# A change to a kernel

A Trainium2 kernel in raw Bass. Each change is traced through the code before it is run; then its result is given, and at the end why.

## The inputs

From the reference program:

~~~python
D_MODEL = 1024
BATCH = 1
SEQ = 512
DEPTH = 1
DEC_BATCH = 1
DEC_SEQ = 64
PAST_LEN = 512
CHUNK = 64
Q_BLOCK = 128
RMS_EPS = 1e-6
SUBLN_EPS = 1e-5
ROPE_THETA = 10000.0
DA_HEADS = 8
DA_DK = 64
DA_DV = 2 * DA_DK
DA_QK_WIDTH = DA_HEADS * 2 * DA_DK
DA_V_WIDTH = DA_HEADS * DA_DV
RG_WIDTH = D_MODEL
RG_BLOCKS = 16
RG_BW = RG_WIDTH // RG_BLOCKS
RG_C = 8.0
CONV_W = 4
N_BRANCH = 2
IN_COLS = 2 * DA_QK_WIDTH + DA_V_WIDTH + 2 * RG_WIDTH + N_BRANCH * D_MODEL
SPLIT_AT = (DA_QK_WIDTH, 2 * DA_QK_WIDTH, 2 * DA_QK_WIDTH + DA_V_WIDTH,
            2 * DA_QK_WIDTH + DA_V_WIDTH + RG_WIDTH, 2 * DA_QK_WIDTH + DA_V_WIDTH + 2 * RG_WIDTH)
MEM_LEN = 256
CA_HEADS = 4
CA_DH = D_MODEL // CA_HEADS
PK_HEADS = 8
PK_DQ = 256
PK_DHALF = PK_DQ // 2
PK_NKEYS = 128
PK_EXPERTS = PK_NKEYS * PK_NKEYS
PK_TOPK = 16
PEER_BLOCK = 256
kernel_name = "hybrid_diffattn_rglru_peer_stream_step"
~~~

The reference program's inputs, by name, type and shape:

~~~text
x_prompt: float32 [1, 512, 1024]
x_sample: float32 [1, 64, 1024]
cache_attn_k: float32 [1, 1, 512, 16, 64]
cache_attn_v: float32 [1, 1, 512, 8, 128]
cache_mem_k: float32 [1, 1, 256, 4, 256]
cache_mem_v: float32 [1, 1, 256, 4, 256]
state_conv: float32 [1, 1, 3, 1024]
state_rglru: float32 [1, 1, 1024]
mem_prompt: float32 [1, 256, 1024]
g_mix: float32 [1, 1024]
w_in: float32 [1, 1024, 7168]
lam_q1: float32 [1, 64]
lam_k1: float32 [1, 64]
lam_q2: float32 [1, 64]
lam_k2: float32 [1, 64]
g_subln: float32 [1, 128]
conv_w: float32 [1, 4, 1024]
conv_b: float32 [1, 1024]
rg_wa: float32 [1, 16, 64, 64]
rg_ba: float32 [1, 1024]
rg_wx: float32 [1, 16, 64, 64]
rg_bx: float32 [1, 1024]
rg_lambda: float32 [1, 1024]
w_out: float32 [1, 1024, 1024]
g_cross: float32 [1, 1024]
g_mem: float32 [1, 1024]
w_cq: float32 [1, 1024, 1024]
w_ck: float32 [1, 1024, 1024]
w_cv: float32 [1, 1024, 1024]
w_co: float32 [1, 1024, 1024]
g_ffn: float32 [1, 1024]
w_pq: float32 [1, 1024, 2048]
pk_keys1: float32 [1, 8, 128, 128]
pk_keys2: float32 [1, 8, 128, 128]
peer_u: float32 [1, 16384, 1024]
peer_v: float32 [1, 16384, 1024]
g_final: float32 [1024]
~~~

## The kernel

This version passes the check below. Parts that the changes do not touch are left out, as marked.

~~~python
import math
import concourse.bass as bass
import numpy as np
from concourse import mybir
F32 = mybir.dt.float32
F32R = mybir.dt.float32r
U32 = mybir.dt.uint32
ALU = mybir.AluOpType
ACT = mybir.ActivationFunctionType
AX = mybir.AxisListType.X
P = 128
D = 1024
KT = D // P
NP_TOK, NS_TOK = 512, 64
NT = NP_TOK + NS_TOK
HALF = NT // 2
ROWS = [128, 128, 128, 128, 64]
T0 = [0, 128, 256, 384, 512]
TILES = len(ROWS)
HEADS, DK, DV = 8, 64, 128
LAM_INIT = 0.8 - 0.6 * math.exp(-0.3 * 0)
PAST = 512
MEM = 256
MT = MEM // P
CA_HEADS, CA_DH = 4, 256
PK_HEADS, NKEYS, TOPK = 8, 128, 16
RG_C = 8.0
CONVW = 4
RMS_EPS, SUBLN_EPS = 1e-6, 1e-5
BANK = 512
BANKS = 8
CHUNK = 512
PIECE = 4 * CHUNK
SEG = NP_TOK + CONVW - 1
XPW = SEG + CONVW - 1 + NS_TOK
CW = XPW - (CONVW - 1)
CA_ = 290
PAR_CW, PAR_CB, PAR_BA, PAR_BX, PAR_SC, PAR_H0, PAR_N = 256, 260, 261, 262, 264, 267, 272
N_CK, N_CV, N_RG, N_K, N_V, N_Q, N_OUT, N_CQ, N_CO, N_PQ = 2, 2, 8, 2, 2, 2, 2, 2, 2, 4
PRE_CHUNKS = N_CK + N_CV + N_RG + N_K + N_V + N_Q + N_OUT + N_CQ + N_CO + N_PQ
EG = 4
GROUPS = NKEYS // EG
CHUNKS = PRE_CHUNKS + 2 * GROUPS
TB = 32
TBN = NT // TB
RANK_GROUPS = 12
C_GROUPS = TBN // 2
EARLY = RANK_GROUPS + C_GROUPS + 1
LATE_PAIRS = (GROUPS - EARLY) // 2 - 1
assert EARLY % 2 == 0 and RANK_GROUPS % 2 == 0 and C_GROUPS % 2 == 1
NEG = -3.0e38
ROUND = 1.5 * 2.0 ** 23
class Steps:
    def __init__(self, eng, sem):
        self.eng, self.sem, self.n, self.i, self.per = eng, sem, 0, None, 0
    def done(self, ins):
        self.n += 1
        ins.then_inc(self.sem, 1)
        self.eng.wait_ge(self.sem, self.n if self.i is None else self.i * self.per + self.n)
    def enter(self, i, per):
        self.i, self.per, self.start = i, per, self.n
    def leave(self, times):
        assert self.n - self.start == self.per, (self.n - self.start, self.per)
        self.n, self.i = self.start + times * self.per, None
class Turns:
    def __init__(self):
        self.n, self.i, self.per = 0, None, 0
    def take(self):
        bank, value = self.n % BANKS, self.n // BANKS + 1
        self.n += 1
        return bank, value if self.i is None else self.i * (self.per // BANKS) + value
    def enter(self, i, per):
        self.i, self.per, self.start = i, per, self.n
    def leave(self, times):
        assert self.n - self.start == self.per and self.per % BANKS == 0
        self.n, self.i = self.start + times * self.per, None
def projection_turns(turns):
    first = [turns.take() for _ in range(TILES)]
    second, turning = [], []
    for i in range(TILES):
        second.append(turns.take())
        if i >= 2:
            turning.append([turns.take(), turns.take()])
    while len(turning) < TILES:
        turning.append([turns.take(), turns.take()])
    return first, second, turning
class Count:
    def __init__(self, n=0):
        self.n, self.i, self.per = n, None, 0
    def up(self, k=1):
        self.n += k
        return self.value()
    def value(self, more=0):
        v = self.n + more
        return v if self.i is None else self.i * self.per + v
    def enter(self, i, per):
        self.i, self.per, self.start = i, per, self.n
    def leave(self, times):
        assert self.n - self.start == self.per, (self.n - self.start, self.per)
        self.n, self.i = self.start + times * self.per, None
def encoder_layer(nc: bass.Bass, block, a: dict, o: dict):
    base = (nc.sbuf_base + 31) // 32 * 32
    cursor = [base]
    def put(name, shape, dt=F32, at=None):
        size = int(np.prod(shape[1:])) * 4
        where = cursor[0] if at is None else at
        t = nc.alloc_sbuf_tensor_at(name, shape, dt, offset=where)
        if at is None:
            cursor[0] += (size + 31) // 32 * 32
        return t
# ... lines 111 to 115 left out
    ident = put("ident", [P, P])
# ... lines 117 to 121 left out
        def __init__(self, start=arena):
            self.at = start
        def put(self, name, shape, dt=F32):
            size = (int(np.prod(shape[1:])) * 4 + 31) // 32 * 32
            t = nc.alloc_sbuf_tensor_at(name, shape, dt, offset=self.at)
            self.at += size
            return t
    sm = {}
    at = 0
# ... lines 131 to 140 left out
    memx = r.put("memx", [P, MT, D])
# ... lines 142 to 210 left out
    chosen = r.put("chosen", [P, TILES, 3, PK_HEADS * TOPK])
# ... lines 212 to 232 left out
    ps = nc.alloc_psum_tensor("ps", [P, BANKS * BANK], F32)
    def bank(b, n=BANK, rows=P):
        return ps[0:rows, b * BANK:b * BANK + n]
    sa_d = nc.dram_tensor("sa_scratch", (KT, P, NT), F32).ap()
    r_d = nc.dram_tensor("r_scratch", (KT, P, NT), F32).ap()
    x2_d = nc.dram_tensor("x2_scratch", (NT, D), F32).ap()
    ge_d = nc.dram_tensor("ge_scratch", ((EARLY - 1) * EG, P, NT), F32).ap()
    c_d = nc.dram_tensor("c_scratch", (TBN, P, NKEYS, TB), F32).ap()
    S = nc.alloc_semaphore
# ... lines 242 to 245 left out
    filled = [S(f"filled{b}") for b in range(BANKS)]
# ... lines 247 to 267 left out
    sa_store = [S(f"sa_store{j}") for j in range(2)]
    r_store = [S(f"r_store{j}") for j in range(2)]
    k_store = [S(f"k_store{j}") for j in range(2)]
    c_store = [S(f"c_store{j}") for j in range(2)]
    c_in = [S(f"c_in{j}") for j in range(2)]
    ge_store = [S(f"ge_store{j}") for j in range(EG)]
    ge_in = [S(f"ge_in{j}") for j in range(EG)]
    y_store = [S(f"y_store{j}") for j in range(2)]
    UNITS = [(i, h) for i in range(TILES) for h in range(HEADS)]
    KQV = [("k", 0), ("k", 1), ("v", 0), ("v", 1), ("q", 0), ("q", 1)]
    TUNITS = [(kind, c, i) for kind, c in KQV for i in range(TILES)]
    def halves(b):
        return ps[:, b * BANK:(b + 2) * BANK].rearrange("p (c n) -> p c n", n=BANK)[:, :, 0:HALF]
    @block.sync
    def _(sp):
        for j in range(2):
            sp.dma_start(raw[:, j, :], a["wts"][j]).then_inc(raw_in[j], 16)
        with sp.Fori(0, CHUNKS - 1) as i:
            for j in range(2):
                sp.wait_ge(w_ready, i * 4 + (2 * j + 2))
                sp.dma_start(raw[:, j, :], a["wts"][i * 2 + (2 + j)]).then_inc(raw_in[j], 16)
    @block.gpsimd
    def _(pool):
# ... lines 291 to 306 left out
    def _(pe):
        turns = Turns()
        pieces = Count()
        release = [0]
        def begin(ins):
            if release[0]:
                ins.then_inc(w_free, 2)
                release[0] = 0
# ... lines 315 to 318 left out
        def fill(out, terms, sem=None):
            for t, (lhs, rhs) in enumerate(terms):
                mm = pe.matmul(out, lhs, rhs, start=t == 0, stop=t == len(terms) - 1)
                if t == 0 and len(terms) > 1:
                    begin(mm)
            if sem is not None:
                mm.then_inc(sem, 1)
            return mm
        def weight(slot, k, cut):
            return wH[:, slot + k // 4, k % 4, cut], wL[:, slot + k // 4, k % 4, cut]
        def chunk(slot, groups, after=None):
            for g, (cols, terms) in enumerate(groups):
                b, value = turns.take()
                pe.wait_ge(emptied[b], value)
                for k in range(KT):
                    if g == 0 and k % 4 == 0:
                        pieces.up(2)
                        pe.wait_ge(w_ready, pieces.value())
                    for t, (lhs, rhs) in enumerate(terms(k)):
                        mm = pe.matmul(cols(b), lhs, rhs, start=k == 0 and t == 0, stop=k == KT - 1 and t == 2)
                        if k == 0 and t == 0:
                            begin(mm)
                mm.then_inc(filled[b], 1)
                if after is not None:
                    after(g)
            release[0] = 1
        def feature_chunk(slot, n_tok, n_parts):
            def make(blk, part):
                w = slice(blk * P, blk * P + P)
                t = slice(part * n_tok, (part + 1) * n_tok)
                def terms(k):
                    h, l = weight(slot, k, w)
                    return (h, actH[:, k, t]), (h, actL[:, k, t]), (l, actH[:, k, t])
                return (lambda b: bank(b, n_tok)), terms
            chunk(slot, [make(blk, part) for blk in range(4) for part in range(n_parts)])
        def token_group(slot, i, rows, t0):
            t = slice(t0, t0 + rows)
            def terms(k):
                h, l = weight(slot, k, slice(0, CHUNK))
                return (actH[:, k, t], h), (actH[:, k, t], l), (actL[:, k, t], h)
            return (lambda b: bank(b, CHUNK, rows)), terms
        def norm(n_tiles, first, rows):
            for i in range(n_tiles):
                turn_tile(i, first, rows)
        def turn_tile(i, first, rows):
            pe.wait_ge(xn_ready, first + i + 1)
            for half in range(2):
                b, value = turns.take()
                pe.wait_ge(emptied[b], value)
                for k in range(4):
                    src = xn[0:rows[i], (first + i) % 2, (half * 4 + k) * P:(half * 4 + k + 1) * P]
                    mm = pe.transpose(ps[:, b * BANK + k * rows[i]:b * BANK + (k + 1) * rows[i]], src,
                                      ident[0:rows[i], 0:rows[i]])
                    if half == 0 and k == 0:
                        begin(mm)
                mm.then_inc(filled[b], 1)
            last[0] = (b, value)
        last = [None]
        def evacuated():
            b, value = last[0]
            pe.wait_ge(emptied[b], value + 1)
# ... lines 380 to 387 left out
        def gates(s, value):
            pe.wait_ge(conv_done, value)
            for w in range(2):
                for cut in (slice(0, CA_), slice(CA_, CW)):
                    b, turn = turns.take()
                    pe.wait_ge(emptied[b], turn)
                    fill(ps[:, b * BANK:b * BANK + cut.stop - cut.start],
                         [(par[:, s, w * P:(w + 1) * P], conv[:, s, cut])], filled[b])
# ... lines 396 to 407 left out
        def turn_rotated(u):
# ... lines 409 to 413 left out
            b, value = turns.take()
            pe.wait_ge(emptied[b], value)
            for k in range(4):
                mm = pe.transpose(ps[:, b * BANK + k * ROWS[i]:b * BANK + (k + 1) * ROWS[i]],
                                  rot[0:ROWS[i], (n - 1) % 2, k * P:(k + 1) * P], ident[0:ROWS[i], 0:ROWS[i]])
                if k == 0:
                    begin(mm)
            mm.then_inc(filled[b], 1)
        u = 0
        for n, (kind, c) in enumerate(KQV):
            slot = 2 * (n % 2)
            for i in range(TILES):
                cols, terms = token_group(slot, i, ROWS[i], T0[i])
                b, value = turns.take()
                pe.wait_ge(emptied[b], value)
                for k in range(KT):
                    if i == 0 and k % 4 == 0:
                        pieces.up(2)
                        pe.wait_ge(w_ready, pieces.value())
                    for t, (lhs, rhs) in enumerate(terms(k)):
                        mm = pe.matmul(cols(b), lhs, rhs, start=k == 0 and t == 0, stop=k == KT - 1 and t == 2)
                        if k == 0 and t == 0:
                            begin(mm)
                mm.then_inc(filled[b], 1)
                if i == TILES - 1:
                    release[0] = 1
# ... lines 440 to 446 left out
        for b in range(BANKS):
            pe.wait_ge(emptied[b], (turns.n - 1 - b) // BANKS + 2)
        pe.wait_ge(mask_in, 16)
        def scores(u):
# ... lines 451 to 453 left out
            if u >= 1 and (i == TILES - 1 or u >= 2):
                pe.wait_ge(p_ready, u if i == TILES - 1 else u - 1)
            if i == TILES - 1:
                pe.wait_ge(ck_in[h % 2], 16 * (h // 2 + 1))
# ... lines 458 to 490 left out
        def weighted(u):
            i, h = UNITS[u]
            rows = ROWS[i]
            pe.wait_ge(aT_ready, u + 1)
            if h == 0 and i > 0:
                pe.wait_ge(turned_used, i)
            if i == TILES - 1:
                pe.wait_ge(cv_in[h % 2], 16 * (h // 2 + 1))
            out = ps[0:rows, 6 * BANK + h * DV:6 * BANK + (h + 1) * DV]
            cols = slice(h * DV, (h + 1) * DV)
            if i < TILES - 1:
                terms = [(aT[:, u % 2, k * P:(k + 1) * P], vtok[:, k, cols]) for k in range(i + 1)]
            else:
                terms = [(aT[:, u % 2, k * rows:(k + 1) * rows], cvv[:, h % 2, k * P:(k + 1) * P]) for k in range(PAST // P)]
                k = PAST // P
                terms.append((aT[0:rows, u % 2, k * rows:(k + 1) * rows], vtok[0:rows, TILES - 1, cols]))
            for t, (lhs, rhs) in enumerate(terms):
                mm = pe.matmul(out, lhs, rhs, start=t == 0, stop=t == len(terms) - 1)
            mm.then_inc(pv_done, 1)
        def turn_outputs(i):
            rows = ROWS[i]
            pe.wait_ge(on_ready, i + 1)
            for h in range(HEADS):
                b = 6 + h // 4
                mm = pe.transpose(ps[:, b * BANK + (h % 4) * rows:b * BANK + (h % 4 + 1) * rows],
                                  osb[0:rows, h * DV:(h + 1) * DV], ident[0:rows, 0:rows])
            mm.then_inc(yt_ready, 1)
        scores(0)
        for u, (i, h) in enumerate(UNITS):
            if u + 1 < len(UNITS):
                scores(u + 1)
            turn_probs(u)
            if h == 1 and i > 0:
                turn_outputs(i - 1)
            if u > 0:
                weighted(u - 1)
        weighted(len(UNITS) - 1)
        turn_outputs(TILES - 1)
        pe.wait_ge(ml_done, TILES)
        def project_and_norm(first):
            for c in range(2):
                chunk(2 * c, [token_group(2 * c, i, ROWS[i], T0[i]) for i in range(TILES)],
                      (lambda g: turn_tile(g - 2, first, ROWS) if g >= 2 else None) if c == 1 else None)
            for i in range(TILES - 2, TILES):
                turn_tile(i, first, ROWS)
            evacuated()
        project_and_norm(MT + TILES)
        for c in range(N_CQ):
            feature_chunk(2 * c, HALF, 2)
        for b in range(BANKS):
            pe.wait_ge(emptied[b], (turns.n - 1 - b) // BANKS + 2)
        pe.wait_ge(mem_in, 64)
        def cross_scores(i):
            rows, src = ROWS[i], i // (TILES - 1)
            if i >= 2:
                pe.wait_ge(ce_ready, i - 1)
            for h in range(CA_HEADS):
                out = ps[0:rows, 2 * (i % 2) * BANK + h * MEM:2 * (i % 2) * BANK + (h + 1) * MEM]
                mm = fill(out, [(qcT[:, 2 * h + k, T0[i]:T0[i] + rows], mkT[:, src, 2 * h + k, :]) for k in range(2)])
            mm.then_inc(cs_ready, 1)
# ... lines 551 to 579 left out
        for b in range(BANKS):
            pe.wait_ge(emptied[b], (turns.n - 1 - b) // BANKS + 2)
        pe.wait_ge(keys_in, 16)
        for i in range(TILES):
# ... lines 584 to 590 left out
        pe.wait_ge(ssb_ready, TILES)
        def up(slot, gelus, between=None):
            for e in range(EG):
                b = 2 * (e % 2)
                pe.wait_ge(ge_ready, gelus(e))
                for part in range(2):
                    t = slice(part * HALF, (part + 1) * HALF)
                    for k in range(KT):
                        if e == 0 and part == 0 and k % 4 == 0:
                            pieces.up(2)
                            pe.wait_ge(w_ready, pieces.value())
                        h, l = weight(slot, k, slice(e * P, (e + 1) * P))
                        for w, (lhs, rhs) in enumerate(((h, actH[:, k, t]), (h, actL[:, k, t]), (l, actH[:, k, t]))):
                            mm = pe.matmul(bank(b + part, HALF), lhs, rhs, start=k == 0 and w == 0,
                                           stop=k == KT - 1 and w == 2)
                            if k == 0 and w == 0 and part == 0 and e == 0:
                                begin(mm)
                    if part == 1:
                        mm.then_inc(u_done, 1)
                    if between is not None:
                        between(2 * e + part)
            release[0] = 1
        with pe.Fori(0, RANK_GROUPS // 2) as i:
            pieces.enter(i, 8)
            for s in range(2):
                up(2 * s, lambda e: i * (2 * EG) + (EG * s + e + 1))
            pieces.leave(RANK_GROUPS // 2)
        pe.wait_ge(chosen_ready, 1)
        for i in range(TILES):
            if i >= 4:
                pe.wait_ge(chT_copied, i - 3)
            for s in range(3):
                at = (4 + i % 4) * BANK + s * P
                mm = pe.transpose(ps[:, at:at + ROWS[i]], chosen[0:ROWS[i], i, s, :], ident[0:ROWS[i], 0:ROWS[i]])
            mm.then_inc(chT_ready, 1)
        pe.wait_ge(chT_copied, TILES)
        pe.sem_inc(c_filled, 4)
        def c_tokens(i, n):
            pe.wait_ge(hot_ready, i * 8 + (n + 1))
            for half in range(2):
                q = 2 * n + half
                pe.wait_ge(c_copied, i * 16 + (q + 1))
                for t in range(4):
                    at = (4 + q % 4) * BANK + t * P
                    mm = pe.matmul(ps[:, at:at + P], hot1[:, n % 2, 4 * half + t, :], hot2[:, n % 2, 4 * half + t, :],
                                   start=True, stop=True)
                mm.then_inc(c_filled, 1)
# ... lines 638 to 646 left out
        def down(slot, s, split, added):
            pe.wait_ge(gl_done, split)
            for d in range(KT):
                b = 4 + 2 * (d % 2)
                pe.wait_ge(acc_added, added(d))
                for part in range(2):
                    t = slice(part * HALF, (part + 1) * HALF)
                    for e in range(EG):
                        if d == 0 and part == 0 and e % 2 == 0:
                            pieces.up(2)
                            pe.wait_ge(w_ready, pieces.value())
                        at = (e % 2) * D + d * P
                        h = wH[:, slot + e // 2].rearrange("p k n -> p (k n)")[:, at:at + P]
# ... lines 660 to 692 left out
    def _(act):
        turns = Turns()
        def wait_filled():
            b, value = turns.take()
            act.wait_ge(filled[b], value)
            return b, value
        def skip(n):
            for _ in range(n):
                turns.take()
        def load_x():
            act.dma_start(xres[:, 0:4, :], a["x"][0:NP_TOK].rearrange("(i p) d -> p i d", p=P)).then_inc(x_in, 16)
            act.dma_start(xres[0:NS_TOK, 4, :], a["x"][NP_TOK:NT]).then_inc(x_in, 16)
        act.dma_start(ident[:, :], a["ident"]).then_inc(const_in, 16)
        act.dma_start(memx[:, :, :], a["mem"].rearrange("(i p) d -> p i d", p=P)).then_inc(memx_in, 16)
        act.dma_start(gain[:, :], a["gains"][0]).then_inc(gain_in, 16)
        load_x()
        for name, t in (("ropec", ropec), ("ropes", ropes), ("ropen", ropen)):
            act.dma_start(t[:, :, :], a[name]).then_inc(rope_in, 16)
        act.dma_start(mask[0:1, :], a["mask"]).then_inc(mask_in, 16)
        sums = [0]
        def squares(n_tiles, src, n):
            act.wait_ge(ssq_clear, n + 1)
            for i in range(n_tiles):
                if sums[0]:
                    act.wait_ge(ssq_ready, sums[0])
                rows = ROWS[i]
                act.activation(sq[0:rows, :], src[0:rows, i, :], ACT.Square, accum_out=sm["ssq"][0:rows, i:i + 1])\
                   .then_inc(ssq_ready, 1)
                sums[0] += 1
            act.wait_ge(var_ready, n + 1)
            act.activation(sm["rstd"][:, 0:n_tiles], sm["rstd"][:, 0:n_tiles], ACT.Sqrt).then_inc(std_ready, 1)
        def high_parts(n_tiles, turning=None):
            for i in range(n_tiles):
                high_tile(i, turning[i] if turning else [turns.take(), turns.take()])
        def high_tile(i, pair):
                for half, (b, value) in enumerate(pair):
                    act.wait_ge(filled[b], value)
                    act.activation(actH[:, half * 4:half * 4 + 4, T0[i]:T0[i] + ROWS[i]],
                                   bank(b, 4 * ROWS[i]).rearrange("p (k t) -> p k t", k=4), ACT.Copy)\
                       .then_inc(acth_done, 1)
        def next_gain(n, tiles):
            act.wait_ge(xn_ready, tiles)
            act.dma_start(gain[:, :], a["gains"][n]).then_inc(gain_in, 16)
        act.wait_ge(memx_in, 16)
        squares(MT, memx, 0)
        high_parts(MT)
# ... lines 739 to 741 left out
        for q in range(N_CK * 4):
            b, value = wait_filled()
            act.activation(mk_sb[:, q, :], bank(b, MEM), ACT.Copy).then_inc(emptied[b], 1)
            act.wait_ge(emptied[b], value + 1)
        act.dma_start(o["mkT"].rearrange("(k p) m -> p k m", p=P), mk_sb[:, :, :]).then_inc(out_done, 16)
        for c in range(N_CV):
            for i in range(MT):
                b, value = wait_filled()
                act.activation(mv_sb[:, i, c * CHUNK:(c + 1) * CHUNK], bank(b), ACT.Copy).then_inc(emptied[b], 1)
                act.wait_ge(emptied[b], value + 1)
        act.dma_start(o["mv"].rearrange("(i p) d -> p i d", p=P), mv_sb[:, :, :]).then_inc(out_done, 16)
        high_parts(TILES)
        act.wait_ge(out_done, 32)
        act.wait_ge(xn_ready, MT + TILES)
        for s in range(2):
            act.dma_start(par[:, s, :], a["par"][s]).then_inc(par_in[s], 16)
        act.dma_start(lamp[:, :], a["lamp"]).then_inc(lamp_in, 16)
        act.dma_start(sm["gsub"], a["gsub"]).then_inc(lamp_in, 16)
        def projections(j, s, first=False, j_old=None, stored=None):
            if not first:
                act.wait_ge(conv_done, j_old + 1)
# ... lines 763 to 781 left out
            act.dma_start(sa_d[j], sga[:, s, :]).then_inc(sa_store[s], 16)
        def gate_block(j, s, first=False):
            for w, (dst, col) in enumerate(((gate_r, PAR_BA), (gate_i, PAR_BX))):
                for cut in (slice(0, CA_), slice(CA_, CW)):
                    b, value = wait_filled()
                    if w == 0 and cut.start == 0 and not first:
                        act.wait_ge(yrec_ready, j)
                    act.activation(dst[:, cut], ps[:, b * BANK:b * BANK + cut.stop - cut.start], ACT.Sigmoid,
                                   bias=par[:, s, col:col + 1]).then_inc(emptied[b], 1)
                    act.wait_ge(emptied[b], value + 1)
            if first:
                act.wait_ge(lam_ready, 1)
            act.activation(lru_a[:, 0:CW], gate_r[:, 0:CW], ACT.Exp, scale=sm["ncall"][:, bass.ds(j, 1)])\
               .then_inc(gate_ready, 1)
            act.activation(lru_t[:, 0:CW], gate_r[:, 0:CW], ACT.Tanh, scale=sm["pcall"][:, bass.ds(j, 1)])\
               .then_inc(gate_ready, 1)
            act.wait_ge(m_ready, j + 1)
            act.activation(lru_m[:, 0:CW], lru_m[:, 0:CW], ACT.Sqrt).then_inc(root_ready, 1)
            act.wait_ge(yrec_ready, j + 1)
            act.dma_start(r_d[j], yrec[:, s, :]).then_inc(r_store[s], 16)
        projections(0, 0, first=True)
# ... lines 803 to 809 left out
        projections(1, 1, first=True)
        gate_block(0, 0, first=True)
# ... lines 812 to 818 left out
        def turned(u):
            kind, c, i = TUNITS[u]
            if kind == "v":
                return
            n = sum(1 for k, _, _ in TUNITS[:u + 1] if k != "v")
            if kind == "k":
                act.wait_ge(rot_ready, n)
                act.dma_start(o["k"][T0[i]:T0[i] + ROWS[i], c * CHUNK:(c + 1) * CHUNK],
                              rot[0:ROWS[i], (n - 1) % 2, :]).then_inc(k_store[(n - 1) % 2], 16)
            b, _ = wait_filled()
            dst = kT if kind == "k" else qT
            act.activation(dst[:, 4 * c:4 * c + 4, T0[i]:T0[i] + ROWS[i]],
                           bank(b, 4 * ROWS[i]).rearrange("p (h t) -> p h t", h=4), ACT.Copy,
                           scale=1.0 if kind == "k" else DK ** -0.5).then_inc(emptied[b], 1)
        for u, (kind, c, i) in enumerate(TUNITS):
            if u == 0:
                skip(1)
                gate_block(N_RG - 1, 1)
                act.dma_start(o["cstate"], cstate[:, :, :]).then_inc(out_done, 16)
                act.dma_start(o["hstate"], hstate[:, :, :]).then_inc(out_done, 16)
                for s in range(2):
                    act.wait_ge(sa_store[s], 16 * N_RG // 2)
                    act.wait_ge(r_store[s], 16 * N_RG // 2)
                act.wait_ge(out_done, 64)
                continue
            if kind == "v":
                b, value = wait_filled()
                act.activation(vtok[0:ROWS[i], i, c * CHUNK:(c + 1) * CHUNK], bank(b, CHUNK, ROWS[i]),
                               ACT.Copy).then_inc(emptied[b], 1)
                if (c, i) == (1, TILES - 1):
                    act.wait_ge(emptied[b], value + 1)
                    act.dma_start(o["v"][0:NP_TOK].rearrange("(i p) d -> p i d", p=P), vtok[:, 0:4, :])\
                       .then_inc(out_done, 16)
                    act.dma_start(o["v"][NP_TOK:NT], vtok[0:NS_TOK, 4, :]).then_inc(out_done, 16)
            else:
                skip(1)
            if u >= 2:
                turned(u - 2)
        turned(len(TUNITS) - 2)
        turned(len(TUNITS) - 1)
        for s in range(2):
            act.wait_ge(k_store[s], 16 * TILES)
        def load_merge(i):
            t = slice(T0[i], T0[i] + ROWS[i])
            act.dma_start(sat[:, :, 0:ROWS[i]], sa_d[:, :, t].rearrange("k p t -> p k t")).then_inc(sat_in, 16)
            act.dma_start(rt[:, :, 0:ROWS[i]], r_d[:, :, t].rearrange("k p t -> p k t")).then_inc(sat_in, 16)
        def load_keys(h):
            act.dma_start(ckv[:, h % 2, :], a["ckT"][h]).then_inc(ck_in[h % 2], 16)
        def load_values(h):
            act.dma_start(cvv[:, h % 2, :].rearrange("p (k d) -> p k d", k=4),
                          a["cv"][:, :, h * DV:(h + 1) * DV]).then_inc(cv_in[h % 2], 16)
        def exps(u):
# ... lines 871 to 873 left out
            if u >= 2:
                act.wait_ge(t_ready, u if (i, h) == (TILES - 1, 0) else u - 1)
            for s in range(2):
                if i < TILES - 1:
# ... lines 878 to 885 left out
        def copy_turned(u):
            i, h = UNITS[u]
            rows = ROWS[i]
            b = 4 + u % 2
            act.wait_ge(t_ready, u + 1)
            if u >= 2:
                act.wait_ge(pv_done, u - 1)
            if i < TILES - 1:
                n = P * (i + 1)
                act.activation(aT[:, u % 2, 0:n], bank(b, n), ACT.Copy).then_inc(aT_ready, 1)
            else:
                n = (PAST // P) * rows
                act.activation(aT[:, u % 2, 0:n], bank(b, n), ACT.Copy)
                act.activation(aT[0:rows, u % 2, n:n + rows], ps[0:rows, b * BANK + n:b * BANK + n + rows],
                               ACT.Copy).then_inc(aT_ready, 1)
        def copy_outputs(i):
            rows = ROWS[i]
            act.wait_ge(pv_done, HEADS * (i + 1))
            act.activation(osb[0:rows, :], ps[0:rows, 6 * BANK:8 * BANK], ACT.Copy).then_inc(osb_ready, 1)
        def root(i):
            act.wait_ge(ovar_ready, i + 1)
            std = sm["orstd"][0:ROWS[i], :]
            act.activation(std, std, ACT.Sqrt).then_inc(ostd_ready, 1)
        def merged_high(i):
            act.wait_ge(merged, i + 1)
            act.activation(actH[:, :, T0[i]:T0[i] + ROWS[i]], sat[:, :, 0:ROWS[i]], ACT.Copy).then_inc(mh_done, 1)
        load_merge(0)
        for h in range(2):
            load_keys(h)
        for u, (i, h) in enumerate(UNITS):
# ... lines 916 to 926 left out
            if i > 0 and h == 3:
                act.wait_ge(ml_done, i)
                load_merge(i)
            if (i, h) == (TILES - 1, 0):
                act.wait_ge(out_done, 96)
                load_values(0)
                load_values(1)
            elif i == TILES - 1 and h >= 2:
                act.wait_ge(pv_done, u - 1)
                load_values(h)
        last = TILES - 1
        copy_turned(len(UNITS) - 1)
        copy_outputs(last)
        root(last)
        merged_high(last)
        act.wait_ge(ml_done, TILES)
        act.wait_ge(out_done, 96)
        load_x()
        next_gain(2, MT + TILES)
        def norm_behind(variances):
            _, second, turning = projection_turns(turns)
            for i in range(TILES):
                rows = ROWS[i]
                b, value = second[i]
                act.wait_ge(emptied[b], value + 1)
                act.wait_ge(ssq_ready, sums[0])
                act.activation(sq[0:rows, :], xres[0:rows, i, :], ACT.Square, accum_out=sm["ssq"][0:rows, i:i + 1])\
                   .then_inc(ssq_ready, 1)
                sums[0] += 1
                act.wait_ge(var_ready, variances + i + 1)
                std = sm["rstd"][0:rows, i:i + 1]
                act.activation(std, std, ACT.Sqrt).then_inc(std_ready, 1)
                if i >= 2:
                    high_tile(i - 2, turning[i - 2])
            return turning
# ... lines 962 to 974 left out
        def cross_exps(i):
            rows = ROWS[i]
            act.wait_ge(cm_ready, i + 1)
            if i >= 2:
                act.wait_ge(ct_ready, i - 1)
            for h in range(CA_HEADS):
                c = 4 * (i % 2) + h
                at = 2 * (i % 2) * BANK + h * MEM
                ins = act.activation(cp[0:rows, i % 2, h * MEM:(h + 1) * MEM], ps[0:rows, at:at + MEM],
                                     ACT.Exp, bias=sm["nmax"][0:rows, c:c + 1], accum_out=sm["mz"][0:rows, c:c + 1])
            ins.then_inc(ce_ready, 1)
# ... lines 986 to 1020 left out
        def gelu(e, n):
            act.wait_ge(u_done, n + 1)
            act.activation(ge[:, e, :].rearrange("p (c n) -> p c n", c=2), halves(2 * (e % 2)), ACT.Gelu)\
               .then_inc(ge_ready, 1)
        def gelu_early(e, n, stored):
            if stored is not None:
                act.wait_ge(ge_store[e], stored)
            gelu(e, n)
            act.wait_ge(ge_ready, n + 3)
            act.dma_start(ge_d[n], ge[:, e, :]).then_inc(ge_store[e], 16)
        for g in range(2):
            for e in range(EG):
                gelu_early(e, EG * g + e, 16 * g if g else None)
        with act.Fori(0, RANK_GROUPS - 2) as i:
            for e in range(EG):
                gelu_early(e, i * EG + (2 * EG + e), i * 16 + 32)
        act.wait_ge(gexp_in, TILES)
        for rows, tiles in ((P, slice(0, TILES - 1)), (NS_TOK, slice(TILES - 1, TILES))):
            g = chosen[0:rows, tiles, 2, :]
            act.activation(g, g, ACT.Exp).then_inc(gexp_out, 1)
        for i in range(TILES):
            rows, at = ROWS[i], (4 + i % 4) * BANK
            act.wait_ge(chT_ready, i + 1)
            act.activation(chosenT[:, :, T0[i]:T0[i] + rows],
                           ps[:, at:at + 3 * P].rearrange("p (s t) -> p s t", s=3)[:, :, 0:rows],
                           ACT.Copy).then_inc(chT_copied, 1)
        act.sem_inc(c_copied, 4)
        def c_group(i, n, stored):
            for k in range(8):
                s, at = k // 4, 8 * (k % 4)
                if k % 4 == 0 and stored is not None:
                    act.wait_ge(c_store[s], stored)
                for half in range(2):
                    q = 16 * n + 2 * k + half
                    act.wait_ge(c_filled, i * 16 + (q + 5))
                    act.activation(cst[:, s, :, at + 4 * half:at + 4 * half + 4],
                                   bank(4 + q % 4).rearrange("p (t e) -> p e t", t=4), ACT.Copy).then_inc(c_copied, 1)
                if k % 2 == 0:
                    gelu_early(k // 2, i * EG + (EG * (RANK_GROUPS + n) + k // 2), i * 16 + 16 * (RANK_GROUPS + n))
                if k % 4 == 3:
                    act.wait_ge(c_copied, i * 16 + (16 * n + 2 * k + 2 + 4))
                    act.dma_start(c_d[i * 2 + (2 * n + s)], cst[:, s, :, :]).then_inc(c_store[s], 16)
# ... lines 1063 to 1066 left out
        def load_c(g, s):
            act.dma_start(cg[:, s], c_d[:, :, bass.ts(g, EG), :].rearrange("b p e t -> p b e t")).then_inc(c_in[s], 16)
        def load_ge(e, n):
            act.dma_start(ge[:, e, :], ge_d[n]).then_inc(ge_in[e], 16)
        def high(e, s, n, used):
            act.wait_ge(gf_ready, n + 3)
            if used is not None:
                act.wait_ge(v_done, used)
            act.activation(gH[:, s, e, :], gf[:, e % 2, :], ACT.Copy).then_inc(gh_done, 1)
# ... lines 1076 to 1104 left out
        def gelu_and_high(e, s, n, used):
            act.wait_ge(gf_ready, n - 1)
            gelu(e, n)
            high(e, s, n, used)
# ... lines 1109 to 1121 left out
        for i in range(TILES):
# ... lines 1123 to 1130 left out
            act.wait_ge(y_ready, i + 1)
            act.dma_start(o["y"][T0[i]:T0[i] + rows, :], yout[0:rows, i % 2, :]).then_inc(y_store[i % 2], 16)
        for s in range(2):
            act.wait_ge(y_store[s], 16 * ((TILES + 1 - s) // 2))
    @block.vector
    def _(ve):
        turns = Turns()
        step = Steps(ve, ve_step)
        def wait_filled():
            b, value = turns.take()
            ve.wait_ge(filled[b], value)
            return b, value
        def skip(n):
            for _ in range(n):
                turns.take()
        xn_groups = []
        sums = [0]
        def normalise(n_tiles, src, n):
# ... lines 1149 to 1158 left out
            for i in range(n_tiles):
                if first + i >= 2:
                    b, value = xn_groups[first + i - 2]
                    ve.wait_ge(filled[b], value)
                rows = ROWS[i]
                ve.scalar_tensor_tensor(xn[0:rows, (first + i) % 2, :], src[0:rows, i, :], sm["rstd"][0:rows, i:i + 1],
# ... lines 1165 to 1173 left out
        todo = []
        def low_parts(tile, i, take):
            for half, (b, value) in enumerate(take):
                ve.wait_ge(acth_done, 2 * tile + half + 1)
                cut = (slice(None), slice(half * 4, half * 4 + 4), slice(T0[i], T0[i] + ROWS[i]))
                ve.tensor_tensor(actL[cut], bank(b, 4 * ROWS[i]).rearrange("p (k t) -> p k t", k=4),
                                 actH[cut].bitcast(F32), ALU.subtract).then_inc(emptied[b], 1)
# ... lines 1181 to 1268 left out
        def turned(u):
            if TUNITS[u][0] != "v":
                turned_groups[u] = turns.take()
        for u, (kind, c, i) in enumerate(TUNITS):
# ... lines 1273 to 1333 left out
        def variance(i):
            rows = ROWS[i]
            ve.wait_ge(osb_ready, i + 1)
            step.done(ve.tensor_tensor(osq[0:rows, :], osb[0:rows, :], osb[0:rows, :], ALU.mult))
            step.done(ve.tensor_reduce(sm["oss"][0:rows, :], osq[0:rows, :].rearrange("p (h d) -> p h d", h=HEADS),
                                       AX, ALU.add))
            ve.tensor_scalar(sm["orstd"][0:rows, :], sm["oss"][0:rows, :], 1.0 / DV, SUBLN_EPS, ALU.mult, ALU.add)\
              .then_inc(ovar_ready, 1)
# ... lines 1342 to 1357 left out
        def merged_low(i):
            t = slice(T0[i], T0[i] + ROWS[i])
            ve.wait_ge(mh_done, i + 1)
            ve.tensor_tensor(actL[:, :, t], sat[:, :, 0:ROWS[i]], actH[:, :, t].bitcast(F32), ALU.subtract)\
              .then_inc(ml_done, 1)
# ... lines 1363 to 1376 left out
        def project_and_norm(n, variances):
            first, second, turning = projection_turns(turns)
            tile0 = len(xn_groups)
            xn_groups.extend(pair[1] for pair in turning)
            ve.wait_ge(gain_in, 16 * (n + 1))
            for c, groups in enumerate((first, second)):
                for i, (b, value) in enumerate(groups):
                    rows = ROWS[i]
                    ve.wait_ge(filled[b], value)
                    part = xres[0:rows, i, c * CHUNK:(c + 1) * CHUNK]
                    ve.tensor_tensor(part, part, bank(b, CHUNK, rows), ALU.add).then_inc(emptied[b], 1)
                    if c == 0:
                        continue
                    sums[0] += 1
                    ve.wait_ge(ssq_ready, sums[0])
                    rstd = sm["rstd"][0:rows, i:i + 1]
                    ve.tensor_scalar(rstd, sm["ssq"][0:rows, i:i + 1], 1.0 / D, RMS_EPS, ALU.mult, ALU.add)\
                      .then_inc(var_ready, 1)
                    ve.wait_ge(std_ready, variances + i + 1)
                    step.done(ve.reciprocal(rstd, rstd))
                    tb, tv = xn_groups[tile0 + i - 2]
                    ve.wait_ge(filled[tb], tv)
                    ve.scalar_tensor_tensor(xn[0:rows, (tile0 + i) % 2, :], xres[0:rows, i, :], rstd, gain[0:rows, :],
                                            ALU.mult, ALU.mult).then_inc(xn_ready, 1)
                    if i >= 2:
                        low_parts(tile0 + i - 2, i - 2, turning[i - 2])
            for i in range(TILES - 2, TILES):
                low_parts(tile0 + i, i, turning[i])
# ... lines 1405 to 1407 left out
        def cross_maxima(i):
            ve.wait_ge(cs_ready, i + 1)
            if i >= 2:
                ve.wait_ge(ce_ready, i - 1)
            rows, at = ROWS[i], 2 * (i % 2) * BANK
            ve.tensor_reduce(sm["nmax"][0:rows, 4 * (i % 2):4 * (i % 2) + 4],
                             ps[0:rows, at:at + 2 * BANK].rearrange("p (h n) -> p h n", h=CA_HEADS), AX, ALU.max,
                             negate=True).then_inc(cm_ready, 1)
# ... lines 1416 to 1493 left out
        ve.sem_inc(chosen_ready, 1)
        ve.wait_ge(chT_copied, TILES)
        step.done(ve.tensor_copy(iota[:, 0:TOPK], iota16[:, :]))
        for k in range(1, NKEYS // TOPK):
# ... lines 1498 to 1515 left out
        def weigh(e, s, n, c_arrived, ge_arrived=None, gelus=None):
            if ge_arrived is not None:
                ve.wait_ge(ge_in[e], ge_arrived)
            else:
                ve.wait_ge(ge_ready, n + 3 if gelus is None else gelus)
            ve.wait_ge(gh_done, n + 1)
            if e == 0:
# ... lines 1523 to 1530 left out
        def add_down(d, m):
            ve.wait_ge(v_done, m + 1)
            part = acc[:, d, :].rearrange("p (c n) -> p c n", c=2)
            ve.tensor_tensor(part, part, halves(4 + 2 * (d % 2)), ALU.add).then_inc(acc_added, 1)
# ... lines 1535 to 1562 left out
        def add_residual(i):
            rows, at = ROWS[i], 2 * (i % 2) * BANK
            ve.wait_ge(yt2_ready, i + 1)
            ve.tensor_tensor(x2b[0:rows, i, :], x2b[0:rows, i, :], ps[0:rows, at:at + 2 * BANK], ALU.add)\
              .then_inc(res_ready, 1)
# ... lines 1568 to 1580 left out
INPUTS = ["wts", "ident", "x", "mem", "gains", "par", "lamp", "gsub", "ropec", "ropes", "ropen", "mask", "ckT", "cv",
          "cmkT", "cmv", "keysT", "iota"]
OUTPUTS = {"y": (NT, D), "k": (NT, D), "v": (NT, D), "mkT": (D, MEM), "mv": (MEM, D), "cstate": (P, KT, 6),
           "hstate": (P, KT, 2)}
def layout(p):
    p = {name: np.asarray(value) for name, value in p.items()}
    f32 = np.float32
    def pieces(w):
        n = w.shape[1] // CHUNK
        return w.reshape(2, 4, P, n, CHUNK).transpose(3, 0, 2, 1, 4).reshape(2 * n, P, PIECE)
    w_in = p["w_in"][0]
    q, k, v, rx, rg, ga, gr = (w_in[:, c * D:(c + 1) * D] for c in range(7))
    recurrent = np.concatenate([w[:, j * P:(j + 1) * P] for j in range(N_RG) for w in (rx, rg, gr, ga)], axis=1)
    u = p["peer_u"][0].reshape(NKEYS, NKEYS, D)
    u = u.reshape(NKEYS, GROUPS, EG, 2, 4, P).transpose(1, 3, 5, 4, 2, 0).reshape(GROUPS, 2, P, PIECE)
    vt = p["peer_v"][0].reshape(NKEYS, GROUPS, 2, 2, D).transpose(1, 2, 0, 3, 4).reshape(GROUPS, 2, P, PIECE)
    experts = [*u[:EARLY], vt[EARLY - 1], *vt[:EARLY - 1], u[EARLY]]
    for g in range(EARLY + 1, GROUPS):
        experts += [u[g], vt[g - 1]]
    experts.append(vt[GROUPS - 1])
    wts = np.concatenate([pieces(p["w_ck"][0]), pieces(p["w_cv"][0]), pieces(recurrent), pieces(k), pieces(v),
                          pieces(q), pieces(p["w_out"][0]), pieces(p["w_cq"][0]), pieces(p["w_co"][0]),
                          pieces(p["w_pq"][0])] + experts)
    def columns(x):
        return np.moveaxis(x.reshape(x.shape[:-1] + (KT, P)), (-2, -1), (0, 1))
    par = np.zeros((KT, P, PAR_N), f32)
    for at, w in ((0, p["rg_wa"][0]), (P, p["rg_wx"][0])):
        for b in range(2):
            par[:, b * 64:b * 64 + 64, at + b * 64:at + b * 64 + 64] = w[b::2]
    par[:, :, PAR_CW:PAR_CW + CONVW] = columns(p["conv_w"][0])
    for at, name in ((PAR_CB, "conv_b"), (PAR_BA, "rg_ba"), (PAR_BX, "rg_bx")):
# ... lines 1612 to 1637 left out
def kernel(**inputs):
# ... lines 1639 to 1642 left out
    a = {name: nc.dram_tensor(name, x.shape, F32, kind="ExternalInput").ap() for name, x in arrays.items()}
    o = {name: nc.dram_tensor(f"out_{name}", shape, F32, kind="ExternalOutput").ap() for name, shape in OUTPUTS.items()}
# ... lines 1645 to 1658 left out
~~~

## The check

Each version is built for the chip and then run in the instruction-level simulator with its race detector on. The run must end, and the outputs must be finite and agree with the reference within bounds. A version can fail by a data race, a semaphore race, a deadlock, NaN or inf, wrong values, a read of memory that it has not written, or a refusal by the build. The simulator fills memory that was never written with NaN and refuses most reads of bytes that still belong to an earlier tile.

## Change 1, to the kernel above

~~~diff
--- before.py
+++ after.py
@@ -274,8 +274,8 @@
     ge_in = [S(f"ge_in{j}") for j in range(EG)]
     y_store = [S(f"y_store{j}") for j in range(2)]
     UNITS = [(i, h) for i in range(TILES) for h in range(HEADS)]
-    KQV = [("k", 0), ("k", 1), ("v", 0), ("v", 1), ("q", 0), ("q", 1)]
-    TUNITS = [(kind, c, i) for kind, c in KQV for i in range(TILES)]
+    VKQ = [("v", 0), ("v", 1), ("k", 0), ("k", 1), ("q", 0), ("q", 1)]
+    TUNITS = [(kind, c, i) for kind, c in VKQ for i in range(TILES)]
     def halves(b):
         return ps[:, b * BANK:(b + 2) * BANK].rearrange("p (c n) -> p c n", n=BANK)[:, :, 0:HALF]
     @block.sync
@@ -420,7 +420,7 @@
                     begin(mm)
             mm.then_inc(filled[b], 1)
         u = 0
-        for n, (kind, c) in enumerate(KQV):
+        for n, (kind, c) in enumerate(VKQ):
             slot = 2 * (n % 2)
             for i in range(TILES):
                 cols, terms = token_group(slot, i, ROWS[i], T0[i])
@@ -525,16 +525,22 @@
             if u > 0:
                 weighted(u - 1)
         weighted(len(UNITS) - 1)
-        turn_outputs(TILES - 1)
-        pe.wait_ge(ml_done, TILES)
-        def project_and_norm(first):
-            for c in range(2):
-                chunk(2 * c, [token_group(2 * c, i, ROWS[i], T0[i]) for i in range(TILES)],
-                      (lambda g: turn_tile(g - 2, first, ROWS) if g >= 2 else None) if c == 1 else None)
+        def before_last_tile(g):
+            if g == 1:
+                turn_outputs(TILES - 1)
+                pe.wait_ge(turned_used, TILES)
+            if g == TILES - 2:
+                pe.wait_ge(ml_done, TILES)
+        def project_and_norm(first, between=None):
+            chunk(0, [token_group(0, i, ROWS[i], T0[i]) for i in range(TILES)], between)
+            chunk(2, [token_group(2, i, ROWS[i], T0[i]) for i in range(TILES)],
+                  lambda g: turn_tile(g - 2, first, ROWS) if g >= 2 else None)
             for i in range(TILES - 2, TILES):
                 turn_tile(i, first, ROWS)
             evacuated()
-        project_and_norm(MT + TILES)
+        assert turns.n % BANKS == 4
+        pe.wait_ge(ml_done, TILES - 1)
+        project_and_norm(MT + TILES, before_last_tile)
         for c in range(N_CQ):
             feature_chunk(2 * c, HALF, 2)
         for b in range(BANKS):
@@ -610,19 +616,24 @@
                     if between is not None:
                         between(2 * e + part)
             release[0] = 1
-        with pe.Fori(0, RANK_GROUPS // 2) as i:
+        with pe.Fori(0, RANK_GROUPS // 2 - 1) as i:
             pieces.enter(i, 8)
             for s in range(2):
                 up(2 * s, lambda e: i * (2 * EG) + (EG * s + e + 1))
-            pieces.leave(RANK_GROUPS // 2)
-        pe.wait_ge(chosen_ready, 1)
-        for i in range(TILES):
-            if i >= 4:
-                pe.wait_ge(chT_copied, i - 3)
-            for s in range(3):
-                at = (4 + i % 4) * BANK + s * P
-                mm = pe.transpose(ps[:, at:at + ROWS[i]], chosen[0:ROWS[i], i, s, :], ident[0:ROWS[i], 0:ROWS[i]])
-            mm.then_inc(chT_ready, 1)
+            pieces.leave(RANK_GROUPS // 2 - 1)
+        up(0, lambda e: EG * (RANK_GROUPS - 2) + e + 1)
+        def turn_choices(n):
+            if n != 3:
+                return
+            pe.wait_ge(chosen_ready, 1)
+            for i in range(TILES):
+                if i >= 4:
+                    pe.wait_ge(chT_copied, i - 3)
+                for s in range(3):
+                    at = (4 + i % 4) * BANK + s * P
+                    mm = pe.transpose(ps[:, at:at + ROWS[i]], chosen[0:ROWS[i], i, s, :], ident[0:ROWS[i], 0:ROWS[i]])
+                mm.then_inc(chT_ready, 1)
+        up(2, lambda e: EG * (RANK_GROUPS - 1) + e + 1, turn_choices)
         pe.wait_ge(chT_copied, TILES)
         pe.sem_inc(c_filled, 4)
         def c_tokens(i, n):
@@ -702,8 +713,8 @@
         def load_x():
             act.dma_start(xres[:, 0:4, :], a["x"][0:NP_TOK].rearrange("(i p) d -> p i d", p=P)).then_inc(x_in, 16)
             act.dma_start(xres[0:NS_TOK, 4, :], a["x"][NP_TOK:NT]).then_inc(x_in, 16)
+        act.dma_start(memx[:, :, :], a["mem"].rearrange("(i p) d -> p i d", p=P)).then_inc(memx_in, 16)
         act.dma_start(ident[:, :], a["ident"]).then_inc(const_in, 16)
-        act.dma_start(memx[:, :, :], a["mem"].rearrange("(i p) d -> p i d", p=P)).then_inc(memx_in, 16)
         act.dma_start(gain[:, :], a["gains"][0]).then_inc(gain_in, 16)
         load_x()
         for name, t in (("ropec", ropec), ("ropes", ropes), ("ropen", ropen)):
@@ -831,8 +842,8 @@
                            bank(b, 4 * ROWS[i]).rearrange("p (h t) -> p h t", h=4), ACT.Copy,
                            scale=1.0 if kind == "k" else DK ** -0.5).then_inc(emptied[b], 1)
         for u, (kind, c, i) in enumerate(TUNITS):
+            group = turns.take()
             if u == 0:
-                skip(1)
                 gate_block(N_RG - 1, 1)
                 act.dma_start(o["cstate"], cstate[:, :, :]).then_inc(out_done, 16)
                 act.dma_start(o["hstate"], hstate[:, :, :]).then_inc(out_done, 16)
@@ -840,9 +851,9 @@
                     act.wait_ge(sa_store[s], 16 * N_RG // 2)
                     act.wait_ge(r_store[s], 16 * N_RG // 2)
                 act.wait_ge(out_done, 64)
-                continue
             if kind == "v":
-                b, value = wait_filled()
+                b, value = group
+                act.wait_ge(filled[b], value)
                 act.activation(vtok[0:ROWS[i], i, c * CHUNK:(c + 1) * CHUNK], bank(b, CHUNK, ROWS[i]),
                                ACT.Copy).then_inc(emptied[b], 1)
                 if (c, i) == (1, TILES - 1):
@@ -850,8 +861,6 @@
                     act.dma_start(o["v"][0:NP_TOK].rearrange("(i p) d -> p i d", p=P), vtok[:, 0:4, :])\
                        .then_inc(out_done, 16)
                     act.dma_start(o["v"][NP_TOK:NT], vtok[0:NS_TOK, 4, :]).then_inc(out_done, 16)
-            else:
-                skip(1)
             if u >= 2:
                 turned(u - 2)
         turned(len(TUNITS) - 2)
@@ -936,13 +945,12 @@
                 load_values(h)
         last = TILES - 1
         copy_turned(len(UNITS) - 1)
+        load_x()
         copy_outputs(last)
         root(last)
+        next_gain(2, MT + TILES)
         merged_high(last)
         act.wait_ge(ml_done, TILES)
-        act.wait_ge(out_done, 96)
-        load_x()
-        next_gain(2, MT + TILES)
         def norm_behind(variances):
             _, second, turning = projection_turns(turns)
             for i in range(TILES):
@@ -1031,19 +1039,25 @@
         for g in range(2):
             for e in range(EG):
                 gelu_early(e, EG * g + e, 16 * g if g else None)
-        with act.Fori(0, RANK_GROUPS - 2) as i:
+        with act.Fori(0, RANK_GROUPS - 3) as i:
             for e in range(EG):
                 gelu_early(e, i * EG + (2 * EG + e), i * 16 + 32)
         act.wait_ge(gexp_in, TILES)
         for rows, tiles in ((P, slice(0, TILES - 1)), (NS_TOK, slice(TILES - 1, TILES))):
             g = chosen[0:rows, tiles, 2, :]
             act.activation(g, g, ACT.Exp).then_inc(gexp_out, 1)
+        def early(e):
+            gelu_early(e, EG * (RANK_GROUPS - 1) + e, 16 * (RANK_GROUPS - 1))
+        early(0)
+        early(1)
         for i in range(TILES):
             rows, at = ROWS[i], (4 + i % 4) * BANK
             act.wait_ge(chT_ready, i + 1)
             act.activation(chosenT[:, :, T0[i]:T0[i] + rows],
                            ps[:, at:at + 3 * P].rearrange("p (s t) -> p s t", s=3)[:, :, 0:rows],
                            ACT.Copy).then_inc(chT_copied, 1)
+        early(2)
+        early(3)
         act.sem_inc(c_copied, 4)
         def c_group(i, n, stored):
             for k in range(8):
@@ -1598,7 +1612,7 @@
     for g in range(EARLY + 1, GROUPS):
         experts += [u[g], vt[g - 1]]
     experts.append(vt[GROUPS - 1])
-    wts = np.concatenate([pieces(p["w_ck"][0]), pieces(p["w_cv"][0]), pieces(recurrent), pieces(k), pieces(v),
+    wts = np.concatenate([pieces(p["w_ck"][0]), pieces(p["w_cv"][0]), pieces(recurrent), pieces(v), pieces(k),
                           pieces(q), pieces(p["w_out"][0]), pieces(p["w_cq"][0]), pieces(p["w_co"][0]),
                           pieces(p["w_pq"][0])] + experts)
     def columns(x):
~~~

### Trace

1. Hunks in order.
   - `KQV` becomes `VKQ`, so the projection units run v, k, q. This affects `TUNITS` and the PE loop.
   - PE: the last `turn_outputs` and the `ml_done` wait move between groups of the first output-projection chunk (banks 4 to 7 and 0).
   - PE: the rank loop drops from 6 trips to 5. Two `up` calls are peeled, and the `chosen` transposes sit inside the second.
   - ACT: the `memx` and `ident` DMAs swap.
   - ACT: the unit loop takes `group` first and loses its `continue`.
   - ACT: `load_x` and `next_gain` move earlier, and one `out_done` wait goes.
   - ACT: the gelu loop drops from 10 trips to 9, with `early` calls around the `chosenT` copies.
   - Host: `pieces(v)` goes before `pieces(k)`.

2. Weights. PE takes two chunks each of v, k, q, at slots `2 * (n % 2)`. The host list now reads v, k, q, two chunks each, so chunk contents match. `wts` keeps its length. Does any printed line still use `KQV`? None does; the PE lines 440 to 446 are left out.

3. ACT turns at u=0. PE takes one group for unit 0. ACT takes `group`, and `gate_block(N_RG - 1, 1)` then takes four turns, as `skip(1)` followed by `gate_block` did. It then waits `filled[b]` for the saved group and copies into `vtok`. For k and q, `turns.take()` replaces `skip(1)`. `turned(u - 2)` still runs only from u=2 and returns for v without taking a turn, so with v at u=0..9 the first turned bank comes at u=12, for unit 10. On PE the matching test in `turn_rotated` is partly left out; the same function served v units in mid-order before.

4. Could the first `vtok` write hit live bytes of the recurrent phase? It comes after `yrec_ready` for the last block, `sa_store` and `r_store` at 64 each, and `out_done` 64. Those close the stores and the recurrence. The v store raises `out_done` from 64 to 96, after the 64 wait has passed, so no wait can be met by mixed increments. `k_store` still gets five stores per parity, matching `16 * TILES`. The vector body for `TUNITS` is left out, including its u=0 case.

5. Weight release. After a v chunk no rotated transpose follows, so the next `begin` is the next chunk's first matmul. That matmul needs its own pieces, in the other slot pair, which was freed during the chunk before. No cycle arises.

6. Output projection, banks. Is `turns.n % BANKS == 4` true? Memory norm 4, ck 8, cv 4, x norm 10, recurrent 8×8=64, gates 8×4=32, projections 30, turns 20: total 172, and 172 mod 8 is 4. This takes the left-out recurrent chunks to be `feature_chunk(…, HALF, 2)`, which their 512 columns fit. The groups therefore land on banks 4, 5, 6, 7, 0.

7. Are banks 4 and 5 free for groups 0 and 1? They held the turned probabilities of units 38 and 39. `weighted(39)` waits `aT_ready` 40, which follows ACT's copies out of both banks. ACT is strict FIFO, so the copy of the last unit that carries no increment is also behind it. Closed.

8. Banks 6 and 7 hold the last weighted outputs. After group 1, `turn_outputs(4)` waits `on_ready` 5, which needs the copy into `osb`, and writes banks 6 and 7. Then `turned_used` 5 is awaited before groups 2 and 3. `weighted` uses the same semaphore at value i before rewriting these banks, so it is the consumer's release. Bank 0 in group 4 held scores. The exponentials that read it precede `p_ready`, `t_ready` and `aT_ready` 40. Closed.

9. Activation columns. Groups 0 to 3 read tiles 0 to 3 of `actH` and `actL`, and `ml_done` 4 is awaited first. After g == 3, `ml_done` 5 is awaited before group 4. `merged_high(4)` writes only columns 512 to 575. Does this deadlock? `ml_done` 5 needs `yt_ready` 5, which PE issues after group 1; groups 2 and 3 need only `turned_used` 5. The vector engine drains groups after its merge, and PE needs no drained bank before group 4. No cycle.

10. `load_x` now follows `copy_turned(39)`, which waits `t_ready` 40 and `pv_done` 38. Score and probability reads are over; `weighted(38)`, `weighted(39)`, `osb` and the last merge are not. If `xres` shares bytes with `vtok`, `cvv`, `aT`, `osb` or `sat`, this is a data race. The placement of `xres` is in left-out lines, so nothing printed shows an overlap. The removed `out_done` 96 wait is covered by the one at unit (4, 0), earlier on the same queue.

11. `next_gain(2, MT + TILES)` waits `xn_ready` 7, long met, so the last printed use of `gain` is past. The vector engine waits `gain_in` before reading the new one. Swapping `memx` and `ident` changes only issue order, and each has its own semaphore.

12. Rank loop on PE. Five trips of 8 pieces, then two `up` calls of 4 pieces: 48 as before. Gelu targets: loop i=0 gives 1..8, i=4 gives 33..40, peeled calls 41..44 and 45..48, equal to the old i=5. `release[0]` is 1 after the traced body, so the peeled first matmul releases the previous chunk.

13. ACT trips. Two peeled groups plus nine loop trips cover groups 0 to 10; i=8 gives n = 40..43 and store wait 160. `early` gives n = 44..47 and store wait 176, as old i=9 did.

14. Interleaving. PE n=44 and n=45 need `ge_ready` 45 and 46, supplied by gelus 42 and 43, before ACT stops at `gexp_in`. PE then waits `chosen_ready`. ACT does the exponentials, then `early(0)` on `u_done` 45 and `early(1)` on 46, both issued before the transposes. Transposes 0 to 3 go out. Number 4 waits `chT_copied` 1, which ACT supplies. PE n=46 and n=47 need `ge_ready` 47 and 48, met by `early(0)` and `early(1)`. `early(2)` and `early(3)` then meet `u_done` 47 and 48. No cycle.

15. PSUM there: `up` uses banks 0 to 3, the transposes banks 4 to 7. `c_tokens` starts only after `chT_copied` 5 and its own `c_copied` waits. The vector engine may start its one-hot work while the last two `up` quarters run; those read `wH`, `wL`, `actH` and `actL`, and the printed lines show no shared bytes.

16. Weighing. Every printed count, bank and wait closes, and no fault is certain. The riskiest new access is the early `load_x` write of `xres`; `copy_turned`'s wait on `t_ready` 40 closes it for score and probability buffers, and the hidden placement leaves a possible data race. Second is the vector engine's unseen u=0 case. A pass is forecast.

Verdict before the run: it passes the check (chance of passing: 77 in 100).

### Result

The version passed the check.

## Why change 1 passed

A near version deadlocked:

~~~text
DeadlockException: Deadlock detected!
simulate(): machine quiescent with 6 timeline(s) still parked — deadlock:
  Core 0: DVE waits for PE, PE waits for DVE.
  The program has branches, so an instruction said to be still to come may never run.
  Core 0: DVE is stuck at I-12304 (EventSemaphore, just before kernel.py:1368): yt_ready (Sem160) is 4 and must be >= 5. PE I-3081 (Matmult, kernel.py:515) would add 1, but comes 57 instructions after I-3021, where PE is stuck.
[cut]
~~~

From that version to this one:

~~~diff
--- before.py
+++ after.py
@@ -532,5 +532,4 @@
             if g == TILES - 2:
                 pe.wait_ge(ml_done, TILES)
-        pe.wait_ge(ml_done, TILES)
         def project_and_norm(first, between=None):
             chunk(0, [token_group(0, i, ROWS[i], T0[i]) for i in range(TILES)], between)
~~~

The change could most easily have broken at the end of attention. The passing kernel ran `turn_outputs(TILES - 1)` and then `pe.wait_ge(ml_done, TILES)`, so the fifth `yt_ready` increment was ahead of the wait on the PE queue. The change moves that call into `before_last_tile`, after group 1 of the first output-projection chunk.

The near version kept the full wait ahead of `project_and_norm`. Its message shows DVE needing `yt_ready` 5 with the value at 4. PE I-3081, the matmult that would add 1, stands 57 instructions beyond I-3021, where PE is stuck. The message as cut does not print PE's wait; since the removed line is the only difference and the deadlock goes with it, it is that `ml_done` wait. `merged_low` raises `ml_done` on DVE, behind `mh_done` and `merged`; the `merge` lines are left out.

This version removes the line. PE first needs `pe.wait_ge(ml_done, TILES - 1)`, value 4, which covers groups 0 to 3. It issues the last `turn_outputs` after group 1, and asks for `ml_done` 5 only at `if g == TILES - 2:`, before group 4 reads the last tile.

The rule, from code and message: an engine must not wait for a value that depends on an instruction later in its own queue.

On a chip. No chip run of this version is shown, and a pass in the simulator leaves that open.

The trace in hindsight. The forecast was right. Step 9 decided it: it asked about a deadlock and found that `ml_done` 5 needs `yt_ready` 5, "which PE issues after group 1", while groups 2 and 3 need only `turned_used` 5. The near run confirms that dependence.

Recounted and correct: 172 turns, 48 pieces, gelu targets 41 to 48, store waits 160 and 176.

Step 6 assumed the form of the left-out recurrent chunks; the new `assert turns.n % BANKS == 4` holds, since the version built. Steps 3, 10 and 15 rested on left-out lines. In the simulator the pass settles step 10's doubt over `xres` and step 16's over the vector engine's first unit.

To carry over. When a producing instruction is moved later on an engine's queue, check every wait that now stands ahead of it on that queue, and follow through the other engines whether its value depends on the moved instruction.
